# A change to a kernel

A Trainium2 kernel in raw Bass. Each change is traced through the code before it is run; then its result is given, and at the end why.

## The inputs

From the reference program:

~~~python
D_MODEL = 1024
BATCH = 1
SEQ = 256
DEPTH = 2
D_FF = 2816
RET_HEADS = 4
RET_QK_DIM = 128
RET_V_DIM = 128
RET_CHUNK = 128
MLA_HEADS = 8
MLA_NOPE = 64
MLA_ROPE = 32
MLA_V = 64
Q_LORA = 256
KV_LORA = 128
Q_BLOCK = 128
ROPE_THETA = 10000.0
EPS = 1e-6
RET_Q_W = RET_HEADS * RET_QK_DIM
RET_V_W = RET_HEADS * RET_V_DIM
IN_SPLITS = [RET_Q_W, RET_Q_W, RET_V_W, RET_V_W, Q_LORA, KV_LORA, MLA_ROPE]
IN_WIDTH = sum(IN_SPLITS)
IN_OFFSETS = list(np.cumsum(IN_SPLITS)[:-1])
MIX_WIDTH = RET_HEADS * RET_V_DIM + MLA_HEADS * MLA_V
DEPTH_2 = 1
GRID_W = 64
ATTN_HEADS = 8
ATTN_KV_HEADS = 2
GQA_GROUP = ATTN_HEADS // ATTN_KV_HEADS
HEAD_DIM = 64
ROPE_AXIS_DIM = HEAD_DIM // 2
HGRN_HEADS = 4
HGRN_DK = 128
HGRN_DV = 128
HGRN_CHUNK = 32
HGRN_SCALE = HGRN_DK ** -0.5
N_GROUPS = 4
EXPERTS_PER_GROUP = 8
N_EXPERTS = N_GROUPS * EXPERTS_PER_GROUP
TOP_K = 2
D_EXPERT = 512
ATTN_Q_W = ATTN_HEADS * HEAD_DIM
ATTN_KV_W = ATTN_KV_HEADS * HEAD_DIM
HGRN_K_W = HGRN_HEADS * HGRN_DK
def setup_inputs(seed=0):
    out = dict(first_inputs(seed))
    for name, value in second_inputs(seed + 1).items():
        if name != "x":
            out[name + "_2"] = value
    return out
def setup_inputs(seed=0):
    import zlib
    import numpy as np
    out = dict(_drawn_inputs(seed))
    spreads = {}
    factors = {'ret_head_norm': 3.318,
     'q_lat_norm': 7.483,
     'kv_lat_norm': 6.282,
     'qn_nope': 5.081,
     'qn_rope': 8.0,
     'kn_nope': 8.0,
     'kn_rope': 8.0,
     'g_mix_2': 3.902,
     'q_norm_2': 8.0,
     'k_norm_2': 8.0,
     'hgrn_norm_2': 18.97,
     'lb_fwd_2': 3.49,
     'lb_bwd_2': 3.903,
     'b_router_group_2': 30.456,
     'b_router_expert_2': 64.0,
     'g_ffn_2': 8.0,
     'w_router_group_2': 3.465,
     'w_router_expert_2': 3.402,
     'w_exp_gate_2': 3.228,
     'w_exp_up_2': 3.019,
     'w_exp_down_2': 3.013}
    for name, (base, spread) in spreads.items():
        noise = np.random.default_rng([zlib.crc32(name.encode()), seed]).standard_normal(out[name].shape)
        drawn = base * np.exp(spread * noise) if base else spread * noise
        out[name] = __import__('jax').numpy.asarray(drawn.astype(out[name].dtype))
    for name, factor in factors.items():
        out[name] = (out[name] * factor).astype(out[name].dtype)
    return out
~~~

## The kernel

This version passes the check below. Parts that the changes do not touch are left out, as marked.

~~~python
import math
from contextlib import ExitStack
import numpy as np
import concourse.bass as bass
from concourse import mybir
ACT = mybir.ActivationFunctionType
ALU = mybir.AluOpType
F32 = mybir.dt.float32
F32R = mybir.dt.float32r
I32 = mybir.dt.int32
AX = mybir.AxisListType.X
P = 128
D = 1024
S = 256
# ... lines 15 to 26 left out
MH, NOPE, ROPE = 8, 64, 32
# ... lines 28 to 32 left out
GH, GD, GC = 4, 128, 32
NCH = S // GC
CPT = P // GC
# ... lines 36 to 45 left out
def constants():
# ... lines 47 to 58 left out
    same = np.arange(P)[:, None] // GC == np.arange(P)[None, :] // GC
    later = np.arange(P)[None, :] >= np.arange(P)[:, None]
    reach = np.stack([same & later, same & later.T], axis=1).astype(np.int32)
    carry = np.broadcast_to((np.arange(HALF) % GC != 0).astype(np.float32), (P, HALF))
# ... lines 63 to 67 left out
    before = np.triu(np.ones((P, P)), 1)
    square = np.concatenate([before, np.ones((P, P))], axis=1).astype(np.float32)
    return {"route": np.ascontiguousarray(route), "square": square, "axial": np.ascontiguousarray(axial.astype(np.float32)), "reach": reach, "carry": np.ascontiguousarray(carry),
            "ident": np.eye(P, dtype=np.float32), "decay": decay.astype(np.float32),
# ... lines 72 to 74 left out
def program(nc, a, out, stages):
    with ExitStack() as ctx:
        def sb(name, shape, dt=F32):
            return ctx.enter_context(nc.sbuf_tensor(name, shape, dt))
        def sem(name):
            return ctx.enter_context(nc.semaphore(name))
        base = (nc.sbuf_base + 31) // 32 * 32
        KB = 1024
        def at(name, shape, kb, dt=F32):
            return nc.alloc_sbuf_tensor_at(name, shape, dt, offset=base + int(kb * KB))
# ... lines 85 to 119 left out
        qrt = at("qrt", [P, T, MH * ROPE], 164)
        prob = [at(f"prob{k}", [P, 2, 3 * P], 164 + 3 * k) for k in range(2)]
        qkT = [at(f"qkT{o}", [P, RH, S], kb) for o, kb in enumerate((170, 104))]
        probT = [at(f"probT{k}", [P, 2, 3 * P], 170 + 3 * k) for k in range(2)]
        qfT = at("qfT", [P, MH, S], 176)
        kfT = at("kfT", [P, MH, S], 184)
        b4 = at("b4", [P, T, CB], 104)
        latn = at("latn", [P, T, LAT], 107.5)
        krn = at("krn", [P, T, ROPE], 110.5)
        krt = at("krt", [P, T, ROPE], 110.75)
        sqq = at("sqq", [P, T, MH * QD], 104)
        gkq = at("gkq", [P, 4], 205.375)
        g_retr = at("g_retr", [P, T, RH * RD], 108)
        q_tab = at("q_tab", [P, 2, T, ROPE], 205.5)
        g_z = [at(f"g_z{d}", [P, GH, S], 128 + 16 * d) for d in range(2)]
        g_l = [at(f"g_l{d}", [P, GH, S], 132 + 16 * d) for d in range(2)]
        g_f = [at(f"g_f{d}", [P, GH, S], 136 + 16 * d) for d in range(2)]
        g_u = [at(f"g_u{d}", [P, GH, S], 140 + 16 * d) for d in range(2)]
# ... lines 138 to 144 stand in the diff
        g_ksr = at("g_ksr", [P, T, GH * GD], 176)
        g_aT = [at(f"g_aT{d}", [P, T, GH * P], 180 + 4 * d) for d in range(2)]
        g_g = at("g_g", [P, T, GH * GD], 188)
        aqkv = at("aqkv", [P, T, 768], 104)
        a_w = at("a_w", [P, T, 640], 192.5)
        reach = at("reach", [P, 2, P], 197.5, I32)
        axial = at("axial", [P, 2, T, AD // 2], 198.5)
        g_hn = at("g_hn", [P, GD], 199)
        g_64 = at("g_64", [P, 2, AD], 199.5)
        g_tab = at("g_tab", [P, T, 2, 4, AD // 2], 201)
        lb_in = at("lb_in", [P, 2, 2, GH], 205.375)
        lb = at("lb", [P, 2, 2, GH], 205.4375)
        dec = at("dec", [P, 2, GH, NCH], 205.5)
        lnlb = at("lnlb", [P, 2, GH], 205.75)
        one_col = at("one_col", [P, 2], 205.8125)
        aT_q = at("aT_q", [P, 4, S], 192.5)
# ... lines 161 to 167 stand in the diff
        merged = [at(f"merged{c}", [P, T, 512], 148 + 8 * c) for c in range(2)]
        ident = at("ident", [P, P], 192)
        decay = at("decay", [P, RH, S], 192.5)
        causal = at("causal", [P, 3 * P], 196.5)
        cos_r = at("cos_r", [P, T, RD // 2], 198)
        sin_r = at("sin_r", [P, T, RD // 2], 198.5)
        cos_m = at("cos_m", [P, T, ROPE // 2], 199)
        sin_m = at("sin_m", [P, T, ROPE // 2], 199.125)
        g_ret = at("g_ret", [P, RH * RD], 199.25)
        g_lat = at("g_lat", [P, LAT], 201.25)
        g_q = at("g_q", [P, ROPE], 202.75)
        g_k = at("g_k", [P, ROPE], 203.125)
        small = at("small", [P, 6, 64], 203.5)
        gate_b = at("gate_b", [P, 2, S], 150)
        up_b = at("up_b", [P, 2, S], 152)
        gate_s = at("gate_s", [P, 2, S], 154)
        up_s = at("up_s", [P, 2, S], 156)
        expert_gu = [at(f"expert_gu{e}", [P, KC, Q, 2 * P], kb) for e, kb in enumerate((0, 48, 142))]
        expert_dn = [at(f"expert_dn{e}", [P, FK, D], kb + 32) for e, kb in enumerate((0, 48, 142))]
# ... lines 187 to 219 left out
        turns = at("turns", [P, T, NF], 143)
        freq = at("freq", [P, NF], 144)
        sums = at("sums", [P, 2, MH, T], 205.25)
        bank = [ctx.enter_context(nc.psum_tensor(f"bank{i}", [P, 512], F32)) for i in range(8)]
        Y = bank[0:4]
        G_, U_ = bank[4:8:2], bank[5:8:2]
        TR = [bank[6], bank[7], bank[4], bank[5]]
        raw_landed = [[sem(f"raw_landed{p}{j}") for j in range(3)] for p in range(2)]
        hi_ready = sem("hi_ready")
        lo_ready = sem("lo_ready")
        split_used = sem("split_used")
        x_loaded = sem("x_loaded")
        consts_loaded = sem("consts_loaded")
        z2_ready = sem("z2_ready")
        zq_ready = sem("zq_ready")
        sig_step = sem("sig_step")
        lf_ready = sem("lf_ready")
# ... lines 237 to 243 stand in the diff
        yhi_ready = sem("yhi_ready")
        ylo_ready = sem("ylo_ready")
        mh_ready = sem("mh_ready")
        rest_loaded = sem("rest_loaded")
        nr_ready = sem("nr_ready")
        mean_ready = sem("mean_ready")
        root_ready = sem("root_ready")
        rb_ready = sem("rb_ready")
        rcol_made = sem("rcol_made")
        rcol_ready = sem("rcol_ready")
        gr_ready = sem("gr_ready")
        lows_copied = sem("lows_copied")
        sums_ready = sem("sums_ready")
        x_ready = sem("x_ready")
        squares_ready = sem("squares_ready")
        xn_ready = sem("xn_ready")
        tr_ready = sem("tr_ready")
# ... lines 261 to 270 left out
        ex2_ready = sem("ex2_ready")
        dec2_ready = sem("dec2_ready")
        dir_ready = sem("dir_ready")
# ... lines 274 to 283 left out
        asc2_ready = sem("asc2_ready")
# ... lines 285 to 336 left out
        exp_ready = sem("exp_ready")
        ptr_ready = sem("ptr_ready")
# ... lines 339 to 364 left out
        ehid_ready = sem("ehid_ready")
        ydown_done = sem("ydown_done")
        y_copied = sem("y_copied")
        give_step = sem("give_step")
        give_ready = sem("give_ready")
        half_given = sem("half_given")
        given = sem("given")
        OPEN = 1
        plan = []
        b0, m0 = 0, SLOTS - 1
        moe = stages[-1][0] == "moe"
        for st in stages[:-1] if moe else stages:
            nb = {"ffn": BATCH_FFN, "mid": BATCH_MID, "mix2": BATCH_MIX2}[st[0]]
            plan.append((st, b0, m0))
            b0, m0 = b0 + nb, m0 + 6 * nb
        def turned_bank(i, k):
            return bank[(6, 7, 0, 1)[k // 2] if plan[i][0][0] == "ffn" else 4 + k // 2]
        def ends_of(i):
# ... lines 383 to 390 stand in the diff
            return sum(plan[k][0][0] == plan[i][0][0] for k in range(i))
        def turned(i):
            return KC * i
        def kinds(kind):
            return sum(p[0][0] == kind for p in plan)
        def roots_by(i):
            return sum({"ffn": 1, "mid": MID_ROOTS, "mix2": 2}[p[0][0]] for p in plan[:i])
        def rcol_index(i):
            return sum(plan[k][0][0] != "mid" for k in range(i))
        def first4(m):
            return [m - 5, m - 4, m - 2, m - 1]
        def mid_pos(i, job, half):
            m, n = plan[i][2], 3 * batches(i)
            if job < 2:
                return first4(m)[2 * half + job]
            if (job, half) == (n - 1, 1):
                return m + 2 * n - 3
            return m + 2 * (job - 2) + half
# ... lines 409 to 451 left out
        def landed_view(par, st, job, half):
# ... lines 453 to 457 left out
            n = (MID_HALF if st[0] == "mid" else MIX2_HALF)[job]
# ... lines 459 to 470 left out
        def _(sp):
            sp.dma_start(ident[:], a["ident"]).then_inc(x_loaded, 16)
# ... lines 473 to 491 left out
            def mid_batch(i, k, wait):
                par = (plan[i][1] + k) % 2
                for j in range(3):
                    if wait is not None:
                        sp.wait_ge(lo_ready, wait[j])
                    src, n = (mid_jobs(plan[i][0][1]) if plan[i][0][0] == "mid" else mix2_jobs())[3 * k + j]
# ... lines 498 to 503 left out
            for i, (st, b, m) in enumerate(plan):
# ... lines 505 to 530 left out
            if moe:
# ... lines 532 to 544 left out
                def gate_up_part(e, j):
# ... lines 546 to 548 left out
                    for half, landed in enumerate((gu_landed, gu_rest_landed)):
# ... lines 550 to 581 left out
        def _(gp):
# ... lines 583 to 594 left out
            for i, (st, b, m) in enumerate(plan):
                if st[0] == "mix2":
# ... lines 597 to 607 left out
                    for e in range(2):
                        weights = g_64[:, e, :].rearrange("p (o d s) -> p o d s", o=1, s=2)
                        for c, (o, k) in enumerate([(0, 0), (1, 1), (1, 0), (0, 1)]):
# ... lines 611 to 613 left out
                    rsqrt(T * GH)
                if st[0] == "ffn":
                    rsqrt(T, nr[:, 0, :])
                if st[0] == "mid":
# ... lines 618 to 629 left out
                    for o, name in enumerate(("qn_nope", "kn_nope")):
# ... lines 631 to 634 left out
                    for o, turn in enumerate((cos_m, sin_m)):
# ... lines 636 to 659 left out
            if moe:
                gp.wait_ge(msc_ready, MH * kinds("mid") + 8)
# ... lines 662 to 668 left out
                gp.wait_ge(ptr_ready, 8 * kinds("mid") + 6)
# ... lines 670 to 672 left out
        def _(act):
# ... lines 674 to 693 left out
            def first_splits(i):
                st, b, m = plan[i]
                for o, (job, half) in enumerate([(0, 0), (1, 0), (0, 1), (1, 1)]):
# ... lines 697 to 738 left out
            def mixer(i):
# ... lines 740 to 762 left out
                def weights(j):
                    act.wait_ge(negmax_ready, 4 * z + j + 1)
                    for g in range(2):
                        for t in range(T):
                            w = slice(0, P) if t == 0 else slice(P, 3 * P)
                            c = 4 * j + 2 * g + t
                            nc.scalar.activation(prob[j % 2][:, g, w], bank[(4, 6)[j % 2] + g][:, w], ACT.Exp,
                                                 scale=small[:, 4, c:c + 1], bias=small[:, 2, c:c + 1],
                                                 accum_out=sums[:, 0, 2 * j + g, t:t + 1]).then_inc(exp_ready, 1)
                def turned_weights(j):
                    for g in range(2):
                        act.wait_ge(ptr_ready, 8 * z + 2 * j + g + 1)
# ... lines 775 to 855 left out
            def mixer2(i):
# ... lines 857 to 860 left out
                def per_head(out, in_, scale, bias, func, d, ready):
                    for h in range(GH):
# ... lines 863 to 865 left out
                def log_forget(d):
# ... lines 867 to 871 left out
                    nc.scalar.activation(g_f[d][:], g_l[d][:], ACT.Exp, scale=-1.0).then_inc(sig_step, 1)
                    act.wait_ge(sig_step, 3 * d + 3)
                    per_head(g_f[d], g_f[d], lb[:, 1], lb[:, 0], ACT.Ln, d, lf_ready)
                def factors(d):
                    act.wait_ge(t2_ready, 3 * d + 1)
                    nc.scalar.activation(g_f[d][:], g_f[d][:], ACT.Exp, bias=one_col[:, 1:2]).then_inc(ex2_ready, 1)
                    act.wait_ge(t2_ready, 3 * d + 2)
                    per_head(g_u[d], g_u[d], -1.0, lnlb, ACT.Exp, d, ex2_ready)
                    act.wait_ge(t2_ready, 3 * d + 3)
                    per_head(g_z[d], g_z[d], 1.0, lnlb, ACT.Exp, d, ex2_ready)
                    last = GC - 1 if d == 0 else 0
                    nc.scalar.activation(dec[:, d, :, :], g_l[d][:].rearrange("p h (n c) -> p h n c", c=GC)[:, :, :, last],
                                         ACT.Exp).then_inc(dec2_ready, 1)
                    act.wait_ge(dec2_ready, d + 1)
                    nc.scalar.activation(g_l[d][:], g_l[d][:], ACT.Exp, bias=one_col[:, 1:2]).then_inc(ex2_ready, 1)
# ... lines 887 to 894 left out
                def weights(j):
                    act.wait_ge(negmax_ready, 4 * kinds("mid") + j + 1)
                    if j > 1:
                        act.wait_ge(ptr_ready, 8 * kinds("mid") + 2 * j - 2)
                    for G in range(AKV):
                        for t in range(T):
                            c = 4 * j + 2 * G + t
                            nc.scalar.activation(a_pr[j % 2][:, G, t, :], bank[2 + 2 * (j % 2) + G][:, t * S:(t + 1) * S], ACT.Exp,
                                                 scale=small[:, 4, c:c + 1], bias=small[:, 2, c:c + 1],
                                                 accum_out=sums[:, 0, 2 * j + G, t:t + 1]).then_inc(exp_ready, 1)
                def turned_weights(j):
                    act.wait_ge(ptr_ready, 8 * kinds("mid") + 2 * j + 1)
# ... lines 907 to 937 left out
                splits(18)
                product(9)
                for t in range(T):
                    nc.scalar.activation(aqkv[:, t, 0:512].rearrange("p (j g d) -> p g j d", j=4, g=AKV),
                                         bank[6 + t][:].rearrange("p (g j d) -> p g j d", j=4, g=AKV), ACT.Identity,
                                         scale=nr[:, 0, t:t + 1]).then_inc(aq2_ready, 1)
                splits(19)
                factors(1)
                splits(24)
                product(11)
                for t in range(T):
                    nc.scalar.activation(g_g[:, t, :], bank[6 + t][:], ACT.Tanh, scale=nr[:, 2, t:t + 1]).then_inc(hgth_ready, 1)
                splits(26)
                product(13)
                for t in range(T):
                    nc.scalar.activation(aqkv[:, t, 512:768], bank[5][:, t * S:(t + 1) * S], ACT.Identity,
                                         scale=nr[:, 0, t:t + 1]).then_inc(aq2_ready, 1)
                act.wait_ge(aq2_ready, 4)
# ... lines 956 to 962 stand in the diff
                act.wait_ge(asc2_ready, 4)
                gates(1)
                for g in range(3):
                    act.wait_ge(atr_ready, g + 1)
                    if g == 0:
                        nc.scalar.activation(aT_k[:], bank[2][:, 0:S], ACT.Copy).then_inc(aT_ready, 1)
                        nc.scalar.activation(aT_q[:, 0, :], bank[2][:, S:2 * S], ACT.Copy).then_inc(aT_ready, 1)
                    else:
                        nj = 2 if g == 1 else 1
                        nc.scalar.activation(aT_q[:, 2 * g - 1:2 * g - 1 + nj, :],
                                             bank[2 + g][:, 0:nj * S].rearrange("p (j c) -> p j c", c=S),
                                             ACT.Copy).then_inc(aT_ready, 1)
                splits(36)
                splits(38)
                act.wait_ge(inter_done, 2)
                gates(2)
                act.wait_ge(o2_ready, 1)
                for t in range(T):
# ... lines 981 to 1005 left out
            def experts(i):
# ... lines 1007 to 1027 left out
                for v_ in range(2):
                    for t in range(T):
                        ins = nc.scalar.activation(diag[:, 2 * (2 + v_) + t, :], ident[:], ACT.Identity, scale=one[:, t, 10 + v_:11 + v_])
# ... lines 1031 to 1052 left out
            for i, (st, b, m) in enumerate(plan):
# ... lines 1054 to 1062 left out
                {"ffn": ffn, "mid": mixer, "mix2": mixer2}[st[0]](i)
# ... lines 1064 to 1066 left out
        def _(dve):
# ... lines 1068 to 1079 left out
            def first_splits(i, part):
                st, b, m = plan[i]
                for o, (job, half) in list(enumerate([(0, 0), (1, 0), (0, 1), (1, 1)]))[part]:
# ... lines 1083 to 1115 left out
            def norm_scale(i):
# ... lines 1117 to 1119 left out
                if plan[i][0][0] != "mid":
                    for t in range(T):
                        nc.vector.tensor_copy(rb[:, t, :], nr[:, 0, t:t + 1].broadcast_to([P, P])).then_inc(rb_ready, 1)
            def result(i, t, h):
# ... lines 1124 to 1127 left out
                elif (t, h) == (1, 0):
                    job, half = (17, 0) if plan[i][0][0] == "mid" else (28, 1)
# ... lines 1130 to 1194 left out
            def mixer(i):
# ... lines 1196 to 1236 left out
                def shares(j):
                    dve.wait_ge(exp_ready, 16 * z + 4 * j + 4)
                    link(nc.vector.reciprocal(sums[:, 1, 2 * j:2 * j + 2, :], sums[:, 0, 2 * j:2 * j + 2, :]))
                    for g in range(2):
                        for t in range(T):
                            w = prob[j % 2][:, g, 0:P] if t == 0 else prob[j % 2][:, g, P:3 * P]
                            ins = nc.vector.tensor_scalar(w, w, sums[:, 1, 2 * j + g, t:t + 1], None, ALU.mult)
# ... lines 1244 to 1257 left out
                for t in range(T):
                    for o, (c0, c1) in enumerate([(0, S), (S, LAT)]):
# ... lines 1260 to 1368 left out
            def mixer2(i):
# ... lines 1370 to 1375 left out
                def chunks(w):
                    return w[:].rearrange("p h (n c) -> p (h n) c", c=GC)
                def column(w, c):
                    return chunks(w)[:, :, c:c + 1].broadcast_to([P, GH * NCH, GC])
# ... lines 1380 to 1387 left out
                def log_sums(d):
                    flat = lambda w: w[:].rearrange("p h c -> p (h c)")
                    dve.wait_ge(sig_step, 3 * d + 3)
                    dve.wait_ge(z2_ready, d + 1)
                    link(nc.vector.tensor_tensor(g_z[d][:], g_z[d][:], g_l[d][:], ALU.add))
                    dve.wait_ge(lf_ready, d + 1)
                    if d == 0:
                        link(nc.vector.tensor_tensor_scan(flat(g_l[0]), carry[:], flat(g_f[0]), 0.0, ALU.mult, ALU.add))
                    else:
                        link(nc.vector.tensor_tensor_scan(flat(g_u[1]), carry[:], flat(g_f[1]), 0.0, ALU.mult, ALU.add))
                        link(nc.vector.tensor_tensor(chunks(g_l[1]), column(g_u[1], GC - 1), chunks(g_u[1]), ALU.subtract))
                        link(nc.vector.tensor_tensor(g_l[1][:], g_l[1][:], g_f[1][:], ALU.add))
                def exponents(d):
                    mid = GC // 2 if d == 0 else GC // 2 - 1
                    nc.vector.tensor_tensor(chunks(g_f[d]), chunks(g_l[d]), column(g_l[d], mid), ALU.subtract).then_inc(t2_ready, 1)
                    link(nc.vector.tensor_tensor(g_z[d][:], g_z[d][:], g_l[d][:], ALU.add))
                    nc.vector.tensor_tensor(chunks(g_u[d]), chunks(g_z[d]), column(g_l[d], mid), ALU.subtract).then_inc(t2_ready, 1)
                def state_exponents(d):
                    last = GC - 1 if d == 0 else 0
                    dve.wait_ge(t2_ready, 3 * d + 2)
                    nc.vector.tensor_tensor(chunks(g_z[d]), column(g_l[d], last), chunks(g_z[d]), ALU.subtract).then_inc(t2_ready, 1)
# ... lines 1409 to 1421 stand in the diff
                    for t in range(T):
                        dve.wait_ge(asc2_ready, 2 * d + t + 1)
                        nc.vector.copy_predicated(g_aT[d][:, t, :].rearrange("p (h c) -> p h c", c=P),
                                                  reach[:, d:d + 1, :].broadcast_to([P, GH, P]),
                                                  bank[4 + t][:].rearrange("p (h c) -> p h c", c=P)).then_inc(aT2_ready, 1)
                def states(d, part):
                    dve.wait_ge(dec2_ready, d + 1)
                    dve.wait_ge(kv2_ready, 2 * d + part + 1)
                    for s_ in range(4 * part, min(4 * part + 4, NCH - 1)):
                        n = s_ if d == 0 else NCH - 1 - s_
                        if s_:
                            dve.wait_ge(state_ready, 7 * d + s_)
                        src = bank[2 + n % 4]
                        for h in range(GH):
                            c = slice(h * GD, (h + 1) * GD)
                            if s_ == 0:
                                ins = nc.vector.tensor_copy(state[d][0][:, c], src[:, c])
                            else:
                                ins = nc.vector.scalar_tensor_tensor(state[d][s_][:, c], state[d][s_ - 1][:, c],
                                                                     dec[:, d, h, n:n + 1], src[:, c], ALU.mult, ALU.add)
                        ins.then_inc(state_ready, 1)
                def largest(j):
                    c = slice(4 * j, 4 * j + 4)
                    for G in range(AKV):
                        dve.wait_ge(msc_ready, MH * kinds("mid") + 2 * j + G + 1)
                        ins = nc.vector.tensor_reduce(small[:, 5, 4 * j + 2 * G:4 * j + 2 * G + 2],
                                                      bank[2 + 2 * (j % 2) + G][:].rearrange("p (t c) -> p t c", c=S), AX, ALU.max)
                    link(ins)
                    nc.vector.scalar_tensor_tensor(small[:, 2, c], small[:, 5, c], -1.0, small[:, 4, c],
                                                   ALU.mult, ALU.mult).then_inc(negmax_ready, 1)
# ... lines 1452 to 1463 stand in the diff
                def low(g, k0, k1, cols, src):
                    dve.wait_ge(yhi_ready, g + 1)
                    nc.vector.tensor_tensor(hlo[:, k0:k1, cols], src[:].rearrange("p (k c) -> p k c", k=k1 - k0),
                                            hhi[:, k0:k1, cols].bitcast(F32), ALU.subtract).then_inc(ylo_ready, 1)
                dve.wait_ge(m2_loaded, 112)
                nc.vector.tensor_tensor(lb[:, 0, :, :], lb_in[:, :, 1, :], lb_in[:, :, 0, :], ALU.subtract).then_inc(lb_ready, 1)
                splits(3)
                dve.wait_ge(lbe_ready, 1)
                link(nc.vector.tensor_scalar(lb[:, 0, :, :], lb[:, 1, :, :], HUGE, 1.0, ALU.min, ALU.add))
                link(nc.vector.reciprocal(lb[:, 0, :, :], lb[:, 0, :, :]))
                link(nc.vector.scalar_tensor_tensor(lb[:, 1, :, :], lb[:, 1, :, :], HUGE, lb[:, 0, :, :], ALU.min, ALU.mult))
                nc.vector.tensor_scalar(lnlb[:], lb[:, 1, :, :], 2.0 ** -63, None, ALU.max).then_inc(lbe_ready, 1)
                dve.wait_ge(rcol_ready, rcol_index(i) + 1)
                logits_of(0)
                splits(7)
                log_sums(0)
                exponents(0)
                splits(9)
# ... lines 1482 to 1507 left out
                for t in range(T):
                    nc.vector.scalar_tensor_tensor(g_g[:, t, :].rearrange("p (h d) -> p h d", d=GD),
                                                   g_g[:, t, :].rearrange("p (h d) -> p h d", d=GD), nr[:, 2, t:t + 1],
                                                   g_hn[:].rearrange("p (o d) -> p o d", o=1).broadcast_to([P, GH, GD]),
# ... lines 1512 to 1521 left out
                def pair(w, h0, h1, e):
                    return w[:, :, h0 * AD:h1 * AD].rearrange("p t (h d s) -> p t h d s", d=AD // 2, s=2)[:, :, :, :, e]
                def table(e, c, n):
                    return g_tab[:, :, e, c:c + 1, :].broadcast_to([P, T, n, AD // 2])
                dve.wait_ge(qtab_ready, 10 * kinds("mid") + 8)
                dve.wait_ge(aq2_ready, 4)
                both_of = [(0, 0, AH), (1, AH, nh)]
                link(*[nc.vector.tensor_tensor(pair(a_w, h0, h1, o), pair(aqkv, h0, h1, 1 - o), table(e, 1 + o, h1 - h0), ALU.mult)
                       for o in range(2) for e, h0, h1 in both_of])
                splits(30)
                link(*[nc.vector.tensor_tensor(pair(aqkv, h0, h1, o), pair(aqkv, h0, h1, o), table(e, 3 * o, h1 - h0), ALU.mult)
                       for o in range(2) for e, h0, h1 in both_of])
# ... lines 1534 to 1547 left out
                for t in range(T):
                    dve.wait_ge(osq_ready, t + 1)
                    link(sum_squares(GH * t, h_sq[:, t, :].rearrange("p (h d) -> p h d", d=GD), GH))
                root([mean_eps(0, T * GH, GD)])
# ... lines 1552 to 1556 left out
                for t in range(T):
                    for h in range(GH):
                        c = slice(h * GD, (h + 1) * GD)
                        ins = nc.vector.scalar_tensor_tensor(yh[:, t, c], bank[t][:, c], r[:, GH * t + h:GH * t + h + 1], g_g[:, t, c],
# ... lines 1561 to 1610 left out
            def experts(i):
# ... lines 1612 to 1654 left out
                xs, h1, h2, tm = (x8[:, :, o, :] for o in (5, 2, 3, 4))
                link(V.tensor_reduce(xs, e8[:].rearrange("p t (g e) -> p t e g", g=NG), AX, ALU.add))
                link(V.tensor_reduce(value(4), xs, AX, ALU.max))
                link(V.tensor_tensor(h1, xs, value(4).broadcast_to([P, T, EG]), ALU.is_equal))
                first_of(h1, tm, EG, 6)
                link(V.scalar_tensor_tensor(tm, h1, -1e30, xs, ALU.mult, ALU.add))
# ... lines 1661 to 1705 left out
                for v, col in enumerate((2, 3)):
                    for t in range(T):
                        ins = V.tensor_scalar(diag[:, 2 * v + t, :], ident[:], one[:, t, col:col + 1], None, ALU.mult)
# ... lines 1709 to 1746 left out
            for i, (st, b, m) in enumerate(plan):
# ... lines 1748 to 1762 left out
                {"ffn": ffn, "mid": mixer, "mix2": mixer2}[st[0]](i)
# ... lines 1764 to 1766 left out
        def _(pe):
# ... lines 1768 to 1774 left out
            def norm_columns(i):
                for g in range(2):
                    for t in range(T):
# ... lines 1778 to 1781 left out
                        for k in range(4 * g, 4 * g + 4):
                            ins = nc.tensor.transpose(turned_bank(i, k)[:, (k % 2) * S + t * P:(k % 2) * S + (t + 1) * P],
                                                      x[:, t, k * P:(k + 1) * P], ident[:])
                            if t == T - 1:
                                ins.then_inc(tr_ready, 1)
            def row_scale(i):
                pe.wait_ge(rb_ready, T * rcol_index(i) + T)
                for t in range(T):
                    ins = nc.tensor.matmul(bank[7 if plan[i][0][0] == "mix2" else 0][:, t * P:(t + 1) * P], rb[:, t, :], ident[:],
                                           start=True, stop=True)
                ins.then_inc(rcol_made, 1)
            def ffn(i):
# ... lines 1794 to 1805 left out
                def gate_up(o, mg, mu, sg_, su_, scale=False):
                    for e, (mm, slot) in enumerate([(mg, sg_), (mu, su_)]):
# ... lines 1808 to 1852 left out
            def mixer(i):
# ... lines 1854 to 1862 left out
                def linear(jobs, outs, n, part=slice(0, 4)):
                    every = [(0, 0), (1, 0), (0, 1), (1, 1)] if jobs[0] == 0 else [(j, h) for j in jobs for h in range(2)]
                    for e, (job, half) in list(enumerate(every))[part]:
# ... lines 1866 to 1875 left out
                def turn_rows(o):
                    for t in range(T):
                        for h in range(RH):
                            ins = nc.tensor.transpose(bank[(0, 1)[o] + 2 * t][:, h * P:(h + 1) * P], rows[:, o, t, h * P:(h + 1) * P], ident[:])
                        ins.then_inc(rtr_ready, 1)
                def turn_heads(o, t):
                    for hh in range(2):
                        for h in range(4):
                            ins = nc.tensor.transpose(bank[(4, 6)[t] + hh][0:QD, h * P:(h + 1) * P],
                                                      (q, kf)[o][:, t, (4 * hh + h) * QD:(4 * hh + h + 1) * QD], ident[:])
# ... lines 1886 to 1898 left out
                def turn_weights(j):
                    for g in range(2):
                        pe.wait_ge(share_ready, 8 * z + 2 * j + g + 1)
                        for o in range(3):
                            ins = nc.tensor.transpose(bank[(4, 6)[j % 2] + g][:, o * P:(o + 1) * P],
                                                      prob[j % 2][:, g, o * P:(o + 1) * P], ident[:])
                        ins.then_inc(ptr_ready, 1)
# ... lines 1906 to 1927 left out
                for t in range(T):
                    for k in range(3):
                        ins = nc.tensor.transpose(bank[4 + t][:, k * P:(k + 1) * P], latn[:, t, k * P:(k + 1) * P], ident[:])
# ... lines 1931 to 2009 left out
                for t in range(T):
                    pe.wait_ge(yret_ready, 2 * z + t + 1)
                    for k in range(4):
                        ins = nc.tensor.transpose(bank[5 + 2 * t][:, k * P:(k + 1) * P], yr[:, t, k * P:(k + 1) * P], ident[:])
# ... lines 2014 to 2032 left out
            def mixer2(i):
# ... lines 2034 to 2043 left out
                def linear(jobs, outs, n, k0=0, part=slice(0, 4), shared=False, end=True):
                    every = halves_of(jobs)
                    for e, (job, half) in list(enumerate(every))[part]:
# ... lines 2047 to 2055 left out
                def linear_columns(jobs, banks):
                    for e, (job, half) in enumerate(halves_of(jobs)):
                        wh, wl = split_parts(job, half, 512)
                        for kk in range(2):
                            k = 4 * (job - jobs[0]) + 2 * half + kk
                            if jobs[0] == 0:
                                pe.wait_ge(hlo_ready, turned(i) + k + 1)
                            for h in range(GH):
                                c = slice(h * GD, (h + 1) * GD)
                                ins = three(banks[h // 2][:, (h % 2) * S:(h % 2 + 1) * S], wh[:, kk, c], wl[:, kk, c],
                                            hhi[:, k, :], hlo[:, k, :], e == 0 and kk == 0 and h % 2 == 0, e == 3 and kk == 1, True)
                        use(ins, job, half)
                        if jobs[0] == 0 and e == 2:
                            row_scale(i)
                def state_rows(d):
                    pe.wait_ge(ex2_ready, 4 * d + 3)
                    for t in range(T):
                        for h in range(GH):
# ... lines 2074 to 2087 stand in the diff
                        pe.wait_ge(aT2_ready, 2 * d + t + 1)
                        for h in range(GH):
                            c = slice(h * P, (h + 1) * P)
                            nc.tensor.matmul(bank[t][:, c], g_aT[d][:, t, c], g_v[:, t, c],
                                             start=d == 0 and h == 0, stop=False, skip_group_check=True)
                def chunk_products(d, part):
                    t = part if d == 0 else 1 - part
                    some = [n % CPT for n in range(NCH) if n // CPT == t and n != (NCH - 1 if d == 0 else 0)]
                    for h in range(GH):
                        c = slice(h * GD, (h + 1) * GD)
                        for j in some:
                            pj = slice(GC * j, GC * (j + 1))
                            ins = nc.tensor.matmul(bank[2 + j][:, c], g_ksr[pj, t, c], g_v[pj, t, c], start=True, stop=True,
                                                   tile_position=(GC * j, 0))
# ... lines 2102 to 2108 stand in the diff
                        for s_ in range(max(4 * part, 1), 4 * part + 4):
                            n = s_ if d == 0 else NCH - 1 - s_
                            j = n % CPT
                            ins = nc.tensor.matmul(bank[t][GC * j:GC * (j + 1), c], g_l[d][:, h, n * GC:(n + 1) * GC],
                                                   state[d][s_ - 1][:, c], start=False, stop=False, tile_position=(0, GC * j),
                                                   skip_group_check=True)
                    ins.then_inc(o2_ready if d and part else inter_done, 1)
                def turn_heads():
                    pe.wait_ge(aqk_ready, 2)
                    for g, parts in enumerate((((4, 0), (0, 1)), ((1, 0), (2, 1)), ((3, 0),))):
                        for j, o in parts:
                            for t in range(T):
                                ins = nc.tensor.transpose(bank[2 + g][:, o * S + t * P:o * S + (t + 1) * P],
                                                          aqkv[:, t, j * P:(j + 1) * P], ident[:])
                        ins.then_inc(atr_ready, 1)
                def match(j):
                    for t in range(T):
                        for G in range(AKV):
                            g = slice(AD * G, AD * (G + 1))
                            ins = nc.tensor.matmul(bank[2 + 2 * (j % 2) + G][:, t * S:(t + 1) * S], aT_q[g, j, t * P:(t + 1) * P],
                                                   aT_k[g, :], start=True, stop=True, tile_position=(AD * G, 0))
# ... lines 2130 to 2143 stand in the diff
                        pe.wait_ge(ready, value + t)
                        for k in range(4):
                            ins = nc.tensor.transpose(banks[t][:, k * P:(k + 1) * P], src[:, t, k * P:(k + 1) * P], ident[:])
                        ins.then_inc(yt_ready, 1)
                def gate_product(c, part):
                    linear((14 + 2 * c, 15 + 2 * c), [bank[6 + t][:] for t in range(T)], 512, part=part)
                linear_columns((0, 1), bank[0:2])
                linear_columns((2, 3), bank[2:4])
                linear_columns((4, 5), bank[4:6])
                pe.wait_ge(rcol_ready, rcol_index(i) + 1)
                linear((6, 7), [bank[6 + t][:] for t in range(T)], 512)
                pe.wait_ge(z2_ready, 2)
                state_rows(0)
                pe.wait_ge(zq_ready, 1)
                scores(0)
                pe.wait_ge(v2_ready, 2)
                linear((8, 9), [bank[6 + t][:] for t in range(T)], 512)
                within(0)
# ... lines 2162 to 2213 left out
                for jj in range(2):
                    for j in range(2):
                        for k in range(2):
                            for G in range(AKV):
                                g = slice(AD * G, AD * (G + 1))
                                ins = nc.tensor.matmul(bank[2 + jj][g, j * S:(j + 1) * S], aqkv[:, k, 640 + G * AD:640 + (G + 1) * AD],
                                                       a_pT[2 * jj + j][:, G, k * S:(k + 1) * S], start=k == 0, stop=k == 1,
                                                       tile_position=(0, AD * G))
# ... lines 2222 to 2250 left out
            def experts(i):
                for t in range(T):
                    for h in range(2):
                        pe.wait_ge(x_ready, 4 * (i - 1) + 2 * t + h + 1)
                        for k in range(4):
                            ins = nc.tensor.transpose(TR[2 * t + h][:, k * P:(k + 1) * P],
                                                      x[:, t, (4 * h + k) * P:(4 * h + k + 1) * P], ident[:])
# ... lines 2258 to 2269 left out
                for t in range(T):
                    ins = nc.tensor.transpose(bank[4][:, t * LOGITS:(t + 1) * LOGITS], logitsT[0:LOGITS, t * P:(t + 1) * P],
                                              ident[0:LOGITS, 0:LOGITS])
                ins.then_inc(logits_done, 1)
                for t in range(T):
                    for h in range(2):
                        nc.tensor.matmul(Y[2 * t + h][:], ident[:], x[:, t, h * 512:(h + 1) * 512], start=True, stop=False,
# ... lines 2277 to 2371 left out
            nc.tensor.transpose(bank[0][:, 0:P], ident[:], ident[:]).then_inc(split_used, OPEN)
            for i, (st, b, m) in enumerate(plan):
# ... lines 2374 to 2376 left out
                {"ffn": ffn, "mid": mixer, "mix2": mixer2}[st[0]](i)
            if moe:
                experts(len(plan))
STAGES = [st for l in range(DEPTH) for st in (("ffn", l, 1), ("mid", l), ("ffn", l, 2))] + [("mix2",), ("moe",)]
def kernel(**inputs):
# ... lines 2382 to 2387 left out
    arrays["lb_cols"] = np.ascontiguousarray(bounds.reshape(2, 2, GH, GD).transpose(3, 0, 1, 2))
# ... lines 2389 to 2394 left out
    norms = np.stack([np.asarray(inputs[n])[i // 3 if i < 6 else 0] for i, n in enumerate(NORMS)])
# ... lines 2396 to 2405 left out
~~~

## The check

Each version is built for the chip and then run in the instruction-level simulator with its race detector on. The run must end, and the outputs must be finite and agree with the reference within bounds. A version can fail by a data race, a semaphore race, a deadlock, NaN or inf, wrong values, a read of memory that it has not written, or a refusal by the build. The simulator fills memory that was never written with NaN and refuses most reads of bytes that still belong to an earlier tile.

## Change 1, to the kernel above

~~~diff
--- before.py
+++ after.py
@@ -138,7 +138,6 @@
         state = [[at(f"state{d}{s_}", [P, GH * GD], kb + 16 * d if s_ < 6 else 172 + 2 * d)
                   for s_, kb in enumerate((128, 130, 136, 138, 140, 142, 0))] for d in range(2)]
         g_q2 = at("g_q2", [P, GH, S], 160)
-        g_kh1 = at("g_kh1", [P, GH, S], 164)
         g_v = at("g_v", [P, T, GH * GD], 168)
         carry = at("carry", [P, HALF], 172)
         g_th = at("g_th", [P, GH, S], 176)
@@ -161,7 +160,6 @@
         aT_k = at("aT_k", [P, S], 200)
         a_pr = [at(f"a_pr{k}", [P, AKV, T, S], 128 + 8 * k) for k in range(2)]
         a_pT = [at(f"a_pT{j}", [P, AKV, 2 * S], kb) for j, kb in enumerate((176, 180, 184, 168))]
-        a_dg = [at(f"a_dg{k}", [P, 4, P], kb) for k, kb in enumerate((172, 110))]
         gate = [at(f"gate{c}", [P, T, 512], kb) for c, kb in enumerate((160, 164, 132, 140))]
         yh = at("yh", [P, T, GH * GD], 144)
         h_sq = at("h_sq", [P, T, 512], 152)
@@ -237,7 +235,7 @@
         hqth_ready = sem("hqth_ready")
         kv2_ready = sem("kv2_ready")
         inter_done = sem("inter_done")
-        adiag_ready = sem("adiag_ready")
+        ashare_ready = sem("ashare_ready")
         apTa_ready = sem("apTa_ready")
         apTd_ready = sem("apTd_ready")
         yt_ready = sem("yt_ready")
@@ -383,8 +381,6 @@
             return sum(4 if p[0][0] == "ffn" else 3 for p in plan[:i])
         def batches(i):
             return {"ffn": BATCH_FFN, "mid": BATCH_MID, "mix2": BATCH_MIX2}[plan[i][0][0]]
-        def halves(d):
-            return [(0, GC // 2), (GC // 2, GC)][::-1 if d else 1]
         def layer(st):
             return 0 if st[0] in ("mix2", "moe") else st[1]
         def kind_index(i):
@@ -956,7 +952,7 @@
                 for t in range(T):
                     nc.scalar.activation(a_w[:, t, :], aqkv[:, t, 0:640], ACT.Square).then_inc(asq_ready, 1)
                 splits(30)
-                act.wait_ge(dir_ready, 6)
+                act.wait_ge(dir_ready, 4)
                 gates(0)
                 state_rows(1)
                 splits(34)
@@ -1409,13 +1405,6 @@
                 def weigh(d):
                     dve.wait_ge(ex2_ready, 4 * d + 1)
                     nc.vector.tensor_tensor(g_f[d][:], g_f[d][:], g_q2[:], ALU.mult).then_inc(dir_ready, 1)
-                    dve.wait_ge(ex2_ready, 4 * d + 2)
-                    if d:
-                        dve.wait_ge(asc2_ready, 2)
-                    for n, (h0, h1) in enumerate(halves(d)):
-                        to = chunks(g_kh1)[:, :, h0:h1]
-                        ins = nc.vector.memset(to, 0.0) if n else nc.vector.tensor_copy(to, chunks(g_u[d])[:, :, h0:h1])
-                    ins.then_inc(dir_ready, 1)
                     dve.wait_ge(ex2_ready, 4 * d + 4)
                     nc.vector.tensor_tensor(g_l[d][:], g_l[d][:], g_q2[:], ALU.mult).then_inc(dir_ready, 1)
                 def mask_scores(d):
@@ -1452,12 +1441,11 @@
                 def shares(j):
                     dve.wait_ge(exp_ready, 16 * kinds("mid") + 4 * j + 4)
                     link(nc.vector.reciprocal(sums[:, 1, 2 * j:2 * j + 2, :], sums[:, 0, 2 * j:2 * j + 2, :]))
-                    if j > 1:
-                        dve.wait_ge(ptr_ready, 8 * kinds("mid") + 2 * j - 2)
                     for G in range(AKV):
                         for t in range(T):
-                            ins = nc.vector.tensor_scalar(a_dg[j % 2][:, 2 * G + t, :], ident[:], sums[:, 1, 2 * j + G, t:t + 1], None, ALU.mult)
-                    ins.then_inc(adiag_ready, 1)
+                            w = a_pr[j % 2][:, G, t, :]
+                            ins = nc.vector.tensor_scalar(w, w, sums[:, 1, 2 * j + G, t:t + 1], None, ALU.mult)
+                        ins.then_inc(ashare_ready, 1)
                 def turned_weights(j):
                     dve.wait_ge(ptr_ready, 8 * kinds("mid") + 2 * j + 2)
                     nc.vector.tensor_copy(a_pT[j][:, 1, :], bank[3 + 2 * (j % 2)][:]).then_inc(apTd_ready, 1)
@@ -2074,14 +2062,13 @@
                             ins = nc.tensor.transpose(bank[2 + t][:, h * P:(h + 1) * P], g_z[d][:, h, t * P:(t + 1) * P], ident[:])
                         ins.then_inc(kst_ready, 1)
                 def scores(d):
-                    pe.wait_ge(dir_ready, 3 * d + 2)
+                    pe.wait_ge(ex2_ready, 4 * d + 2)
+                    pe.wait_ge(dir_ready, 2 * d + 1)
                     for t in range(T):
                         c = slice(t * P, (t + 1) * P)
                         for h in range(GH):
-                            for kh, (h0, h1) in zip((g_kh1, g_u[d]), halves(d)):
-                                o, w = (v_.rearrange("p (n c) -> p n c", c=GC)[:, :, h0:h1]
-                                        for v_ in (bank[4 + t][:, h * P:(h + 1) * P], g_f[d][:, h, c]))
-                                ins = nc.tensor.matmul(o, kh[:, h, c], w, start=True, stop=True)
+                            ins = nc.tensor.matmul(bank[4 + t][:, h * P:(h + 1) * P], g_u[d][:, h, c], g_f[d][:, h, c],
+                                                   start=True, stop=True)
                         ins.then_inc(asc2_ready, 1)
                 def within(d):
                     for t in range(T):
@@ -2102,7 +2089,7 @@
                     ins.then_inc(kv2_ready, 1)
                 def across(d, part):
                     t = part if d == 0 else 1 - part
-                    pe.wait_ge(dir_ready, 3 * d + 3)
+                    pe.wait_ge(dir_ready, 2 * d + 2)
                     pe.wait_ge(state_ready, 7 * d + (3, 7)[part])
                     for h in range(GH):
                         c = slice(h * GD, (h + 1) * GD)
@@ -2130,14 +2117,12 @@
                             if t == T - 1:
                                 ins.then_inc(msc_ready, 1)
                 def turn_weights(j):
-                    pe.wait_ge(exp_ready, 16 * kinds("mid") + 4 * j + 4)
-                    pe.wait_ge(adiag_ready, j + 1)
                     for G in range(AKV):
+                        pe.wait_ge(ashare_ready, 2 * j + G + 1)
                         for k in range(2):
                             for t in range(T):
-                                ins = nc.tensor.matmul(bank[2 + 2 * (j % 2) + G][:, k * S + t * P:k * S + (t + 1) * P],
-                                                       a_pr[j % 2][:, G, t, k * P:(k + 1) * P], a_dg[j % 2][:, 2 * G + t, :],
-                                                       start=True, stop=True)
+                                ins = nc.tensor.transpose(bank[2 + 2 * (j % 2) + G][:, k * S + t * P:k * S + (t + 1) * P],
+                                                          a_pr[j % 2][:, G, t, k * P:(k + 1) * P], ident[:])
                         ins.then_inc(ptr_ready, 1)
                 def turn_rows(src, ready, value, banks, o=0):
                     for t in range(T):
~~~

### Trace

1. Hunks in order.
 - The `g_kh1` buffer (164 KB) goes.
 - The `a_dg` buffers (172 and 110 KB) go.
 - Semaphore `adiag_ready` becomes `ashare_ready`.
 - `halves` goes.
 - ScalarE's wait before `gates(0)` goes from `dir_ready` 6 to 4.
 - `weigh(d)` loses the `g_kh1` block, a `dir_ready` increment and the waits on `ex2_ready` 4d+2 and `asc2_ready` 2.
 - `shares(j)` scales `a_pr[j % 2]` in place, increments `ashare_ready` once per G and drops its `ptr_ready` wait.
 - `scores(d)` waits on `ex2_ready` 4d+2 and `dir_ready` 2d+1, then does one full matmul per head.
 - `across` waits 2d+2.
 - `turn_weights` becomes transposes of `a_pr` against `ident`, and waits on `ashare_ready` only.

2. `dir_ready` counts. `weigh(d)` now increments after the `g_f` product and after the `g_l` product. d=0 gives 1 and 2; d=1 gives 3 and 4. `scores(0)` waits 1, `scores(1)` waits 3: each is the `g_f[d]` product. `across(0)` waits 2, `across(1)` waits 4: each is the `g_l[d]` product. ScalarE's 4 is the end of `weigh(1)`, as 6 was. All increments come from VectorE in program order, so no value has two meanings. Every wait printed is re-based.

3. Does `scores` still see `g_u[d]`? ScalarE writes it in `per_head(g_u[d], ..., ex2_ready)`, the second of four increments per direction: the removed line `dve.wait_ge(ex2_ready, 4 * d + 2)` stood before a read of `g_u`. PE now waits the same value itself, 2 and then 6. The body of `per_head` is left out, but that removed wait and `state_rows`' 4d+3 agree on one increment per call. `g_f[d]` is covered by `dir_ready` 2d+1.

4. What else did the old wait 3d+2 carry for `scores(1)`? It implied VectorE's order up to the copy, `ex2_ready` 6 and `asc2_ready` 2. The first is nearly kept through `dir_ready` 3, an instruction of the same `weigh(1)` with nothing but the `g_kh1` work between. The second is now explicit. The third is PE's own earlier work. For PSUM, banks 4 and 5 still hold the d=0 scores until `mask_scores(0)` has read them. `within(0)` waits `aT2_ready` 1 and 2 on PE and stands before the second direction in the printed order. The exact place of `scores(1)` is in left-out lines, which this diff leaves alone. Nothing printed opens a bank conflict.

5. Overlays. `gate[0]` at 160 covers `g_q2`; its last reader is the `g_l[1]` product, `dir_ready` 4, which ScalarE waits for. `gate[1]` at 164 covered `g_kh1`, which has no reader now; its `asc2_ready` 4 wait stays, harmless. The state tiles that overwrite `g_u` and `g_f` follow `kv2_ready` waits on PE products. Removing the `g_kh1` read takes a hazard away.

6. Is the score arithmetic the same? For d=0 the old code gave queries 0:16 the keys of `g_kh1`, with keys 16:32 zeroed, and queries 16:32 the whole `g_u`. The new matmul computes `g_u.T @ g_f` for the full 128 by 128 block. Entries that differ are a key in the later half against a query in the earlier half of a chunk. `reach` is `same & later`, so for d=0 these are false. For d=1 the reversed halves give the mirrored case, and `same & later.T` is false there. `copy_predicated` takes only true entries, so `g_aT` gets the same values.

7. Can those unwanted entries overflow? `g_f` holds exp(l − l_mid) and `g_u` the inverse with the key's factor. An early query with a late key multiplies two growing numbers: up to 31 steps of −ln f, where each factor alone spans about 16. Float32 gives out near 88 nats, so a mean of nearly 3 nats per step is needed for one channel. Inputs are drawn in left-out lines; `g_mix_2` is multiplied by 3.902, which widens the gate logits, and the lower bound caps the loss in many channels. Ordinary averages of 1 to 2 nats give 30 to 60. A tail above 88 is possible but not shown. Even then the inf or NaN sits in masked entries that the predicated copy does not transfer. A complaint would need a check on the intermediate itself. This stays open as the main risk.

8. `shares(j)`, j=0: waits for exps up to 4 past the base, so all four `a_pr[0]` slices and their sums have landed. The reciprocal is inside `link`, like its neighbours whose results are read next. Four in-place multiplies with a [P,1] scalar follow; SBUF to SBUF float32 on VectorE is legal, and exact overlap reads and writes the same element. `ashare_ready` becomes 1 after G=0, t=1, and 2 after G=1; the t=0 multiply precedes on the same strict FIFO queue, which the Trainium skill's PSUM page gives for VectorE.

9. j=2 reuses `a_pr[0]`. ScalarE waits `ptr_ready` base + 2·2−2 = 2, meaning both groups of `turn_weights(0)` are finished. `shares(2)` follows those exps, so its dropped `ptr_ready` wait guarded only `a_dg`. j=3 waits 4 for `a_pr[1]` likewise.

10. `turn_weights(j)`: G waits 2j+G+1, values 1 to 8 over j=0..3, matching two increments per j. The dropped `exp_ready` wait is implied, since VectorE waited for all four exps before the first increment. That also covers ScalarE's read of banks 2+2(j%2)+G before PE overwrites them. `transpose(out, in_, ident)` gives `in_.T`, float32 to float32 PSUM, 128 by 128. Old `a_pr.T @ diag` scaled each query column by its reciprocal; scaling rows of `a_pr` first gives the same. `ident` at 192 KB is alive, as the old code read it here too.

11. Neither PE nor VectorE gains a cyclic wait: exps, shares, transposes, copies run one way. No new space is taken, and no printed use of `halves`, `a_dg`, `adiag_ready` or `g_kh1` remains.

12. Weighing. Counters, overlays and shapes agree. The riskiest new access is the full score matmul, whose extra entries could overflow; `copy_predicated` with `reach` keeps them out of the result. The in-place `a_pr` write is closed by ScalarE's `ptr_ready` wait. The forecast is a pass, with non-finite intermediates as the chief alternative.

Verdict before the run: it passes the check (chance of passing: 66 in 100).

### Result

The version produced NaN or inf.

~~~text
NonfiniteError: bank4 has 3 nonfinite elements, 0.00457763671875%
~~~

## Trying a fix

Step 7 found it: the full matmul in `scores` pairs a chunk's `g_u` and `g_f` across its middle on the unwanted side. `bank4` is the t=0 output; 3 of its 65536 elements overflowed before `reach` could mask them. The `g_kh1` split keeps those products out.

~~~diff
--- before.py
+++ after.py
@@ -139,4 +139,5 @@
                   for s_, kb in enumerate((128, 130, 136, 138, 140, 142, 0))] for d in range(2)]
         g_q2 = at("g_q2", [P, GH, S], 160)
+        g_kh1 = at("g_kh1", [P, GH, S], 164)
         g_v = at("g_v", [P, T, GH * GD], 168)
         carry = at("carry", [P, HALF], 172)
@@ -382,4 +383,6 @@
         def batches(i):
             return {"ffn": BATCH_FFN, "mid": BATCH_MID, "mix2": BATCH_MIX2}[plan[i][0][0]]
+        def halves(d):
+            return [(0, GC // 2), (GC // 2, GC)][::-1 if d else 1]
         def layer(st):
             return 0 if st[0] in ("mix2", "moe") else st[1]
@@ -953,5 +956,5 @@
                     nc.scalar.activation(a_w[:, t, :], aqkv[:, t, 0:640], ACT.Square).then_inc(asq_ready, 1)
                 splits(30)
-                act.wait_ge(dir_ready, 4)
+                act.wait_ge(dir_ready, 6)
                 gates(0)
                 state_rows(1)
@@ -1406,4 +1409,11 @@
                     dve.wait_ge(ex2_ready, 4 * d + 1)
                     nc.vector.tensor_tensor(g_f[d][:], g_f[d][:], g_q2[:], ALU.mult).then_inc(dir_ready, 1)
+                    dve.wait_ge(ex2_ready, 4 * d + 2)
+                    if d:
+                        dve.wait_ge(asc2_ready, 2)
+                    for n, (h0, h1) in enumerate(halves(d)):
+                        to = chunks(g_kh1)[:, :, h0:h1]
+                        ins = nc.vector.memset(to, 0.0) if n else nc.vector.tensor_copy(to, chunks(g_u[d])[:, :, h0:h1])
+                    ins.then_inc(dir_ready, 1)
                     dve.wait_ge(ex2_ready, 4 * d + 4)
                     nc.vector.tensor_tensor(g_l[d][:], g_l[d][:], g_q2[:], ALU.mult).then_inc(dir_ready, 1)
@@ -2063,11 +2073,12 @@
                         ins.then_inc(kst_ready, 1)
                 def scores(d):
-                    pe.wait_ge(ex2_ready, 4 * d + 2)
-                    pe.wait_ge(dir_ready, 2 * d + 1)
+                    pe.wait_ge(dir_ready, 3 * d + 2)
                     for t in range(T):
                         c = slice(t * P, (t + 1) * P)
                         for h in range(GH):
-                            ins = nc.tensor.matmul(bank[4 + t][:, h * P:(h + 1) * P], g_u[d][:, h, c], g_f[d][:, h, c],
-                                                   start=True, stop=True)
+                            for kh, (h0, h1) in zip((g_kh1, g_u[d]), halves(d)):
+                                o, w = (v_.rearrange("p (n c) -> p n c", c=GC)[:, :, h0:h1]
+                                        for v_ in (bank[4 + t][:, h * P:(h + 1) * P], g_f[d][:, h, c]))
+                                ins = nc.tensor.matmul(o, kh[:, h, c], w, start=True, stop=True)
                         ins.then_inc(asc2_ready, 1)
                 def within(d):
@@ -2090,5 +2101,5 @@
                 def across(d, part):
                     t = part if d == 0 else 1 - part
-                    pe.wait_ge(dir_ready, 2 * d + 2)
+                    pe.wait_ge(dir_ready, 3 * d + 3)
                     pe.wait_ge(state_ready, 7 * d + (3, 7)[part])
                     for h in range(GH):
~~~

The zeroed half of `g_kh1` removes the overflowing products, and all `dir_ready` counts return to three per direction. Its 4 KB at 164 were not reused by the change. The in-place `shares`, `ashare_ready` and the transposes stay without `a_dg`. That attention part has not yet been reached by a passing run, so a hidden race there is the remaining risk, but its printed waits agree. Chance of passing: 93 in 100.

The patched version passed the check.

The message names only the bank, which other products also use. That the score matmul filled it is shown by the patch, which differs from the failed version only in the score half. The run confirms that the split scores stay finite, and it bears out the in-place `a_pr` scaling with `ashare_ready`; it was not a run on a chip. The patch cures the fault and gives up the score half of the change: `g_kh1`, its copy and memset, and three `dir_ready` increments per direction are back. "A chunk's" is too narrow: the removed zeros also stood between different chunks of a block.

## Why change 1 failed

The deciding rule is the check's: a version fails by NaN or inf, and the message applies it to a PSUM bank on the way to the outputs. `reach` is false at every altered entry, yet the mask could not spare the version. Before the change the zeroed half of `g_kh1` kept the growing keys away from the queries whose `g_f` grows. By the printed code only the checker objects, since `mask_scores` copies no masked entry. Chip: not run.

The trace in hindsight. Step 7 met the cause and let it go. It wrote "inf or NaN sits in masked entries that the predicated copy does not transfer" and left the point open, and step 12 relied on `copy_predicated` with `reach` to keep the extra entries out of the result. Here the check failed on non-finite values on the way, so the mask applied later could not help.

"Ordinary averages of 1 to 2 nats" rested on no printed line. The removed block was the evidence: since `reach` already masks these products, zeroing exactly the half of the keys whose factor grows served to bound them.

Step 6 was also too narrow. For d=0 `g_kh1` zeroed the late keys of all four chunks in a block, so without it early queries of any chunk meet late keys of every chunk; for d=1 the halves swap. Those too are masked. The patched version keeps all of them bounded.

To carry over. When a change removes the zeroing of operands before a matmul whose result is masked afterwards, bound the exponents of the products that the mask will discard. A check on intermediate values can see them before the mask does.
